# Two layers of feed-forwards around mixed dilated and neighbourhood attention

A Trainium2 kernel in raw Bass, and a series of changes to it. Each change is traced through the code, then its result is given.

Each of two layers runs a gated feed-forward, a mixer with dilated and neighbourhood heads, and a second feed-forward. The fp32 operands of the weight products are split into an upper float32r part and a lower remainder (`w_hi`/`w_lo`, `a_hi`/`a_lo`), and the tensor engine forms three products of these parts in PSUM. Weights stream through a ring of `RING` = 3 `raw` slots; the scalar engine mostly writes the upper parts and the vector engine the lower ones. At the start the first two weight units and the four transposed input groups are split in smaller pieces, so that products can begin early. All order between the engines comes from counting semaphores such as `part_hi`, `part_lo`, `xT_done`, `xT_hi`, `xT_lo` and `split_free`.

## The inputs

The reference program's inputs, by name, type and shape:

~~~text
x: float32 [1, 256, 1024]
ffn1_norm: float32 [2, 1024]
ffn1_w_up: float32 [2, 1024, 5632]
ffn1_w_down: float32 [2, 2816, 1024]
mix_norm: float32 [2, 1024]
w_in: float32 [2, 1024, 5888]
na_rel_bias: float32 [2, 8, 15, 31]
w_branch_a: float32 [2, 256, 1024]
w_branch_b: float32 [2, 512, 1024]
w_out: float32 [2, 1024, 1024]
ffn2_norm: float32 [2, 1024]
ffn2_w_up: float32 [2, 1024, 5632]
ffn2_w_down: float32 [2, 2816, 1024]
final_norm: float32 [1024]
~~~

## The kernel

This version passes the check below. Parts that the changes do not touch are left out, as marked.

~~~python
from contextlib import ExitStack
import concourse.bass as bass
import numpy as np
from concourse import mybir
ALU = mybir.AluOpType
ACT = mybir.ActivationFunctionType
F32 = mybir.dt.float32
F32R = mybir.dt.float32r
BF16 = mybir.dt.bfloat16
P = 128
SEQ = 256
TT = SEQ // P
D = 1024
KT = D // P
DEPTH = 2
D_FF = 2816
HD = 64
HALF = HD // 2
DIL_PATTERNS = ((128, 1), (512, 4), (2048, 16))
GROUPS = len(DIL_PATTERNS)
GROUP_HEADS = 4
DIL_HEADS = GROUPS * GROUP_HEADS
NA_HEADS = 8
HEADS = DIL_HEADS + NA_HEADS
GRID_W = 64
NA_COLS = 16
REL_ROWS, REL_COLS = 15, 31
DIL_W = DIL_HEADS * HD
STRIDE = DIL_PATTERNS[1][1]
RUN = SEQ // STRIDE
assert all(d % STRIDE == 0 for _, d in DIL_PATTERNS[1:]) and P % RUN == 0
NA_W = NA_HEADS * HD
NA_AT = 3 * DIL_W
GATE_AT = NA_AT + 3 * NA_W
EPS = 1e-6
NEG_INF = -1e30
NB = 512
GAP = 1920
UNIT = 2048
RING = 3
FC = 256
CHUNKS = D_FF // FC
F_UNITS = 3 * CHUNKS
M_UNITS = 30
L_UNITS = 2 * F_UNITS + M_UNITS
F1_AT, M_AT, F2_AT = 0, F_UNITS, F_UNITS + M_UNITS
assert F_UNITS % RING == 0 and M_UNITS % RING == 0
PHASES = 3
PAIRS = HEADS // 2
DIL_PAIRS = DIL_HEADS // 2
NA_BLOCKS = GRID_W // NA_COLS
NA_KCOLS = 2 * NA_COLS
ROWS_N = SEQ // GRID_W
NA_KEYS = ROWS_N * NA_KCOLS
NA_Q = SEQ // NA_BLOCKS
QUARTER = P // 4
REL_SPAN = 2 * ROWS_N - 1
STRIP = (REL_SPAN - 1) * REL_COLS + NA_KCOLS + NA_COLS
NA_KINDS = 3
KIND = (0, 1, 1, 2)
assert NA_COLS * NA_HEADS == P and NA_KEYS == P and 2 * NA_Q == P and NA_BLOCKS == 2 * TT
V_AT, VC_AT, NQ_AT, G_AT, BA_AT, BB_AT, O_AT = 6, 8, 9, 15, 23, 24, 26
PROJ_CHUNKS = 12
QK_CHUNKS = (0, 1, 2, 5, 6)
Y_AT = 22
C_MASK = 0
C_BLOCK = C_MASK + TT * SEQ
C_NAMASK = C_BLOCK + (GROUPS - 1) * P
C_COS = C_NAMASK + GRID_W
C_SIN = C_COS + TT * HALF
C_IDENT = C_SIN + TT * HALF
C_ALL = C_IDENT + P
def chunk_steps(i):
    if i < 4:
        return (2 * i, 2 * i + 1)
    if i == 4:
        return (VC_AT,)
    return (NQ_AT + 2 * (i - 5), NQ_AT + 2 * (i - 5) + 1)
def step_chunk(m):
    for i in range(PROJ_CHUNKS):
        if m in chunk_steps(i):
            return i, chunk_steps(i).index(m)
    return None, 0
SCORES_AT = {9: (0,), 10: (1,), 11: (2, 3), 13: (4, 5), 16: (6, 7), 18: (8, 9)}
TURN_AT = {10: 0, 11: 1, 12: 2, 14: 4, 17: 6, 19: 8}
TURN_MID = {12: 3, 14: 5, 17: 7, 19: 9}
VALUES_AT = {12: (1,), 13: (2, 3), 16: (4, 5), 18: (6, 7), 20: (8, 9)}
VALUES_MID = {10: (0,)}
MIX_AT = 19
def first_of(p):
    return p if p < 2 else p // 2 * 2
def end_of(p):
    return p + 1 if p < 2 else p // 2 * 2 + 2
def build(nc, x_in, gains, w_up, w_down, w_in, rel_bias, w_a, w_b, w_out, consts, out):
    bias_rows = nc.dram_tensor("bias_rows", [DEPTH, P, NA_HEADS, TT, NA_KEYS], F32, kind="Internal").ap()
    bias_strips = nc.dram_tensor("bias_strips", [DEPTH, P, STRIP], F32, kind="Internal").ap()
    bias_kinds = nc.dram_tensor("bias_kinds", [P, NA_KINDS, DEPTH, REL_SPAN * NA_KCOLS], F32, kind="Internal").ap()
    v_rows = nc.dram_tensor("v_rows", [DEPTH, SEQ, NA_W], F32, kind="Internal").ap()
    with ExitStack() as ctx:
        def sb(name, shape, dt=F32):
            return ctx.enter_context(nc.sbuf_tensor(name, shape, dt))
        def sem(name):
            return ctx.enter_context(nc.semaphore(name))
# ... lines 104 to 146 left out
        flat_probs = probs[:, :, :, :].rearrange("p a t k -> p (a t k)")
        def blocks(flat, i):
            return flat[:, i * NB:(i + 1) * NB].rearrange("p (b s) -> p b s", b=2)
        u_low, u_sum, tanh_u, v_low = (blocks(flat_gates, 4 + i) for i in range(4))
# ... lines 151 to 165 left out
        banks = [ctx.enter_context(nc.psum_tensor(f"banks{i}", [P, 2, NB], F32)) for i in range(4)]
        bank = [banks[i // 2][:, i % 2, :] for i in range(8)]
        U_BANKS, V_BANKS = banks[0], banks[1]
        TR = (2, 3, 4, 6)
        ROWS = 7
        ACC = ((4, 5), (6, 7))
        PROJ = ((0, 1), (4, 5))
        SC = (6, 7)
        PT, OB = 2, 3
        YT = (6, 7, 2)
        BANK_A = ((0, 1), (6, 7))
        BANK_B = ((4, 2), (5, 3))
        MT = (0, 1)
# ... lines 179 to 185 left out
        gainT_ready = sem("gainT_ready")
        bias_spread = [sem(f"bias_spread{l}") for l in range(DEPTH)]
        strips_written = sem("strips_written")
        na_mask_loaded = sem("na_mask_loaded")
        kinds_loaded = sem("kinds_loaded")
        kinds_masked = sem("kinds_masked")
        kinds_written = sem("kinds_written")
        v_written = sem("v_written")
        v_near_loaded = sem("v_near_loaded")
        bias_loaded = sem("bias_loaded")
        raw_arrived = [sem(f"raw_arrived{i}") for i in range(RING)]
        hi_done = sem("hi_done")
        first_arrived = sem("first_arrived")
        part_arrived = [sem(f"part_arrived{h}") for h in range(4)]
        part_hi = sem("part_hi")
        part_lo = sem("part_lo")
        lo_done = sem("lo_done")
        split_free = sem("split_free")
        x_updated = sem("x_updated")
        xg_ready = sem("xg_ready")
        xT_done = sem("xT_done")
        xT_hi = sem("xT_hi")
        xT_lo = sem("xT_lo")
        squares_done = sem("squares_done")
        pool_chain = sem("pool_chain")
        end_mean = sem("end_mean")
        numbers_set = sem("numbers_set")
        rstd_ready = sem("rstd_ready")
        rows_turned = sem("rows_turned")
        rows_ready = sem("rows_ready")
        u_low_done = sem("u_low_done")
# ... lines 217 to 263 left out
        GROUP_END = ((0, 0), (0, 1), (1, 0), (1, 1))
        LAST = DEPTH * PHASES
        def groups(ph):
            return GROUP_END if ph == LAST else GROUP4
        def residues(rows):
            return rows.rearrange("(j r) d -> r j d", r=STRIDE)
        def stream_part(tile, r):
            at = r * RUN % P
            return tile[at:at + RUN, r * RUN // P, :]
        def yT_parts(yT, j):
            src = bank[YT[j]][:, :].rearrange("p (f s) -> p f s", f=2)
            if j == 0:
                return [(yT[:, 0:2, :], src)]
            return [(by_residue(yT[:, 2 * j + f, :]), by_block(src[:, f, :])) for f in range(2)]
        def keys(h):
            return SEQ if h < GROUP_HEADS else P
        def head_part(flat, h, t):
            at = h % 4 * SEQ + t * P
            return flat[:, at:at + P]
        def score_at(h, t):
            return t * SEQ if h < GROUP_HEADS else h // 2 % 2 * SEQ + t * P
        def probs_part(h, t):
            return probs[:, h % 2, t, :] if h < GROUP_HEADS else head_part(flat_probs, h, t)
        def product_at(h, t):
            return ((h // 2 % 2 if h >= GROUP_HEADS else 0) * 2 * TT + h % 2 * TT + t) * HD
        def turned_bank(h):
            if keys(h) == SEQ:
                return bank[PT + h % 2][:, 0:SEQ * TT]
            return bank[PT][:, h % 2 * SEQ:(h % 2 + 1) * SEQ]
        def first_key_col(c):
            return min(max(c * NA_COLS - NA_COLS // 2, 0), GRID_W - NA_KCOLS)
        def by_block(flat):
            return flat.rearrange("p (c g s) -> p g c s", c=NA_BLOCKS, s=NA_COLS // STRIDE)
        def by_residue(flat):
            return flat.rearrange("p (g c s) -> p g c s", c=NA_BLOCKS, s=NA_COLS // STRIDE)
        def unit_used(eng, l, at, u, c=None):
            n = l * L_UNITS + at + u + 1 + RING
            eng.wait_ge(split_free, n if c is None else n + c * 3)
        def load_x(eng, g):
            t, n = GROUP4[g]
            runs = x[:, t, n * NB:(n + 1) * NB]
            for i in range(P // RUN):
                r = t * (P // RUN) + i
                eng.dma_start(runs[i * RUN:(i + 1) * RUN, :], residues(x_in)[r, :, n * NB:(n + 1) * NB]).then_inc(x_loaded[g], 16)
        def x_ready(eng, ph, g):
            if ph == 0:
                eng.wait_ge(x_loaded[g], 16 * P // RUN)
            else:
                eng.wait_ge(x_updated, (ph - 1) * 4 + g + 1)
# ... lines 313 to 315 left out
            def unit(n, slot, parts):
                sp.wait_ge(lo_done, n + 1)
                for dst, src in parts(raw[slot]):
                    sp.dma_start(dst, src).then_inc(raw_arrived[slot], 16)
            def up_unit(f, l, c, a):
                src = w_up[f].rearrange("l (k p) n -> l p k n", p=P)
                def parts(place):
                    to = place[:, :].rearrange("p (k n) -> p k n", n=FC)
                    for h in range(2):
                        cols = src[:, :, 4 * h:4 * h + 4, a * D_FF:(a + 1) * D_FF]
                        yield to[:, 4 * h:4 * h + 4, :], cols[l, :, :, bass.ts(c, FC)]
                return parts
            def rows_unit(w, l, k0):
                src = w.rearrange("l (k p) n -> l p k n", p=P)
                def parts(place):
                    for j in range(2):
                        yield place[:, j * D:(j + 1) * D], src[l, :, k0 + j, :]
                return parts
            def down_unit(f, l, c):
                rows = w_down[f].rearrange("l (k p) n -> l k p n", p=P)
                def parts(place):
                    for j in range(2):
                        yield place[:, j * D:(j + 1) * D], rows[l, c * 2 + j, :, :]
                return parts
            def cols_unit(l, c0, a):
                src = w_in.rearrange("l (k p) n -> l p k n", p=P)
                def parts(place):
                    to = place[:, :].rearrange("p (k n) -> p k n", n=NB)
                    for j in range(2):
                        k = 4 * a + 2 * j
                        yield to[:, 2 * j:2 * j + 2, :], src[l, :, k:k + 2, c0:c0 + NB]
                return parts
# ... lines 348 to 350 left out
                def parts(place):
                    to = place[:, :].rearrange("p (k n) -> p k n", n=NB)
                    for j in range(2):
                        c0 = j * DIL_W + g * w
                        yield to[:, :, j * w:(j + 1) * w], src[l, :, 4 * a:4 * a + 4, c0:c0 + w]
                return parts
            def last_v_unit(l):
                src = w_in.rearrange("l (k p) n -> l p k n", p=P)
                c0 = 2 * DIL_W + NB
                def parts(place):
                    to = place[:, :].rearrange("p (k n) -> p k n", n=DIL_W - NB)
                    for j in range(2):
                        yield to[:, 4 * j:4 * j + 4, :], src[l, :, 4 * j:4 * j + 4, c0:NA_AT]
                return parts
            def first_part(a, h):
                src = w_up[0].rearrange("l (k p) n -> l p k n", p=P)
                to = raw[a][:, :].rearrange("p (k n) -> p k n", n=FC)
                for k in (4 * h, 4 * h + 2):
                    arrived = first_arrived if (a, k) == (0, 0) else part_arrived[2 * a + h]
                    sp.dma_start(to[:, k:k + 2, :], src[0, :, k:k + 2, a * D_FF:a * D_FF + FC]).then_inc(arrived, 16)
# ... lines 371 to 509 left out
        def _(act):
# ... lines 511 to 524 left out
            def transposed_hi(ph, g):
                t, n = GROUP4[g]
                act.wait_ge(xT_done, ph * 4 + g + 1)
                for j in range(4):
                    k = 4 * n + j
                    upper = act.activation(a_hi[:, k, t * P:(t + 1) * P], bank[TR[g]][:, j * P:(j + 1) * P], ACT.Copy,
                                           scale=gainT[:, ph * KT + k:ph * KT + k + 1])
                upper.then_inc(xT_hi, 1)
            def sum_squares(ph, g):
                t, n = groups(ph)[g]
                x_ready(act, ph, g)
                if g >= 2:
                    act.wait_ge(squares_done, ph * 4 + g - 1)
                act.activation(squares[:, g % 2 * NB:(g % 2 + 1) * NB], x[:, t, n * NB:(n + 1) * NB], ACT.Square,
                               scale=(1 if ph == LAST else 2) * D ** -0.5,
                               accum_out=half_sums[:, n, t:t + 1]).then_inc(squares_done, 1)
# ... lines 541 to 557 left out
            def next_hi(l, f, at):
                if f == 0 or l < DEPTH - 1:
                    hi(l, at, F_UNITS)
            def feed_forward(l, f, at):
# ... lines 562 to 567 left out
                def u_lower(c):
                    if isinstance(c, int) and c == 0:
                        unit_used(act, l, at, 0)
                    else:
                        unit_used(act, l, at, -1, c)
                    act.activation(u_low, U_BANKS[:, :, SEQ:2 * SEQ], ACT.Copy).then_inc(u_low_done, 1)
                def v_lower(c):
                    if isinstance(c, int) and c == 0:
                        unit_used(act, l, at, 1)
                    else:
                        unit_used(act, l, at, 0, c)
                    act.activation(v_low, V_BANKS[:, :, SEQ:2 * SEQ], ACT.Copy).then_inc(v_low_done, 1)
                def tanh(c):
                    act.wait_ge(u_scaled, ff * CHUNKS + c + 1)
                    act.activation(tanh_u, u_sum, ACT.Tanh).then_inc(tanh_done, 1)
                def hT_upper(c, dst):
                    act.wait_ge(hT_done, ff * CHUNKS + c + 1)
                    act.activation(dst, hT, ACT.Copy).then_inc(hT_hi_done, 1)
                u_lower(0)
                hi(l, at, 3)
                v_lower(0)
                act.wait_ge(rows_turned, ff + 1)
                act.activation(half_rstd_rows, bank[ROWS][:, 0:SEQ], ACT.Copy).then_inc(rows_ready, 1)
                hi(l, at, 4)
                tanh(0)
# ... lines 593 to 607 left out
            def mixer(l):
                ph = l * PHASES + 1
                input_begin(l, ph, M_AT)
                for m in range(M_UNITS):
# ... lines 612 to 616 left out
                    if i is not None and chunk_steps(i)[-1] == m - 1:
# ... lines 618 to 621 left out
                        for t in range(TT):
# ... lines 623 to 627 left out
                            if i >= 8:
                                g0 = (i - 8) * NB
                                act.activation(gates[:, t, g0:g0 + NB], src[:, :], ACT.Tanh,
                                               scale=half_rstd[:, t:t + 1]).then_inc(gates_done, 1)
                                continue
                            w = NB
# ... lines 634 to 637 left out
                            else:
                                dst = qk_raw[:, t, :]
                            act.activation(dst, src[:, 0:w], ACT.Copy, scale=rstd[:, t:t + 1]).then_inc(proj_read, 1)
                    for p in SCORES_AT.get(m, ()):
                        for hh in range(2):
# ... lines 643 to 649 left out
                    for j, i in enumerate(QK_CHUNKS):
                        if m == chunk_steps(i)[-1] + 2:
                            act.wait_ge(qkT_done, l * 5 + j + 1)
                            for s in range(2):
# ... lines 654 to 660 left out
                                if i == 5:
# ... lines 662 to 665 left out
                                    continue
                                act.activation(dst, ft, ACT.Copy, scale=HD ** -0.5 if is_q else 1.0).then_inc(qkT_read, 1)
                    if m == MIX_AT:
                        act.wait_ge(mix_exp_in, l + 1)
                        act.activation(mix_e[:, :, :], mix_d[:, :, :], ACT.Exp).then_inc(mix_exp, 1)
                    if m == Y_AT:
                        for j in range(3):
                            act.wait_ge(yT_done, l * 3 + j + 1)
                            for dst, src in yT_parts(yT_hi, j):
                                half = act.activation(dst, src, ACT.Copy)
                            half.then_inc(yT_hi_done, 1)
                    if m == O_AT - 1:
                        for g, (t, n) in enumerate(GROUP4):
                            act.wait_ge(mT_done, l * 4 + g + 1)
                            act.activation(a_hi[:, 4 * n:4 * n + 4, t * P:(t + 1) * P],
                                           bank[MT[g % 2]][:, :].rearrange("p (k s) -> p k s", k=4),
                                           ACT.Copy).then_inc(mT_hi, 1)
            def first_quarter_hi(q):
                act.wait_ge((first_arrived, part_arrived[0])[q], 16)
                part = slice(q * NB, (q + 1) * NB)
                act.activation(w_hi[0][:, part], raw[0][:, part], ACT.Copy).then_inc(part_hi, 1)
            def first_hi(a, h):
                act.wait_ge(part_arrived[2 * a + h], 32)
                half = act.activation(w_hi[a][:, h * D:(h + 1) * D], raw[a][:, h * D:(h + 1) * D], ACT.Copy)
                half.then_inc(part_hi if h == 0 else hi_done, 1)
            act.wait_ge(warm_set, 1)
            act.activation(credits[:, 2 * RING:2 * RING + 1], warm[:, 0:1], ACT.Copy)
            act.wait_ge(gainT_ready, 1)
            transposed_hi(0, 0)
            transposed_hi(0, 1)
            first_quarter_hi(0)
            first_quarter_hi(1)
            first_hi(1, 0)
            sum_squares(0, 0)
            transposed_hi(0, 2)
            sum_squares(0, 1)
            first_hi(0, 1)
            transposed_hi(0, 3)
            first_hi(1, 1)
            sum_squares(0, 2)
            sum_squares(0, 3)
            act.dma_start(cst[:, 0:C_IDENT], consts[:, 0:C_IDENT]).then_inc(consts_loaded, 16)
            for l in range(DEPTH):
                feed_forward(l, 0, F1_AT)
                mixer(l)
                feed_forward(l, 1, F2_AT)
            for t in range(TT):
                for n in range(2):
                    sum_squares(LAST, 2 * t + n)
                act.wait_ge(rstd_ready, LAST + t + 1)
                act.wait_ge(xg_ready, 2 * t + 1)
                act.activation(xg[:, t, 0:NB], xg[:, t, 0:NB], ACT.Copy, scale=rstd[:, t:t + 1]).then_inc(left_ready, 1)
                act.wait_ge(left_ready, t + 1)
                act.wait_ge(result_ready, t + 1)
                r = t * P // RUN + 1
# ... lines 721 to 723 left out
        def _(dve):
# ... lines 725 to 727 left out
            def lo(l, at, u, c=None):
                slot = (at + u) % RING
                n = l * L_UNITS + at + u
                if c is not None:
                    n = n + c * 3
                dve.wait_ge(hi_done, n + 1)
                dve.tensor_tensor(w_lo[slot][:, :], raw[slot][:, :], w_hi[slot][:, :].bitcast(F32),
                                  ALU.subtract).then_inc(lo_done, 1)
            def update(l, ph, end, g):
                t, n = groups(ph)[g]
# ... lines 738 to 742 left out
                factor = 0.5 if (ph - 1) % PHASES == 1 else half_rstd[:, t:t + 1]
                dve.scalar_tensor_tensor(part, bank[ACC[t][n]][:, :], factor, part, ALU.mult, ALU.add).then_inc(x_updated, 1)
            def scaled(g):
                t, n = groups(LAST)[g]
                dve.wait_ge(x_updated, (LAST - 1) * 4 + g + 1)
                dve.tensor_tensor(xg[:, t, n * NB:(n + 1) * NB], x[:, t, n * NB:(n + 1) * NB],
                                  gain[:, n * NB:(n + 1) * NB], ALU.mult).then_inc(xg_ready, 1)
            def transposed_lo(ph, g):
                t, n = GROUP4[g]
                dve.wait_ge(xT_hi, ph * 4 + g + 1)
                for j in range(4):
                    k = 4 * n + j
                    lower = dve.scalar_tensor_tensor(a_lo[:, k, t * P:(t + 1) * P], bank[TR[g]][:, j * P:(j + 1) * P],
                                                     gainT[:, ph * KT + k:ph * KT + k + 1],
                                                     a_hi[:, k, t * P:(t + 1) * P].bitcast(F32), ALU.mult, ALU.subtract)
                lower.then_inc(xT_lo, 1)
            def input_groups(l, ph, at):
                update(l, ph, at, 0)
# ... lines 761 to 770 left out
            def end_groups(l):
                dve.wait_ge(gain_loaded, 16)
                for t in range(TT):
# ... lines 774 to 782 left out
                    dve.tensor_scalar(xg[:, t, NB:2 * NB], xg[:, t, NB:2 * NB], rstd[:, t:t + 1], None,
                                      ALU.mult).then_inc(result_ready, 1)
            def next_lo(l, f, at):
                if f == 0 or l < DEPTH - 1:
                    lo(l, at, F_UNITS)
            def feed_forward(l, f, at):
# ... lines 789 to 792 left out
                def u_add(c):
                    dve.wait_ge(u_low_done, ff * CHUNKS + c + 1)
                    dve.tensor_tensor(u_sum, U_BANKS[:, :, 0:SEQ], u_low, ALU.add).then_inc(u_read, 1)
                def u_scale(c):
                    dve.wait_ge(u_read, ff * CHUNKS + c + 1)
                    dve.tensor_tensor(u_sum, u_sum, half_rstd_rows.unsqueeze(1).to_broadcast([P, 2, SEQ]),
                                      ALU.mult).then_inc(u_scaled, 1)
                def gate(c):
                    dve.wait_ge(tanh_done, ff * CHUNKS + c + 1)
                    dve.scalar_tensor_tensor(tanh_u, tanh_u, 1.0, u_sum, ALU.add, ALU.mult).then_inc(gated_done, 1)
                def v_add(c):
                    dve.wait_ge(v_low_done, ff * CHUNKS + c + 1)
                    dve.tensor_tensor(v_low, V_BANKS[:, :, 0:SEQ], v_low, ALU.add).then_inc(v_read, 1)
                def product(c):
                    dve.wait_ge(v_read, ff * CHUNKS + c + 1)
                    dve.wait_ge(gated_done, ff * CHUNKS + c + 1)
                    dve.tensor_tensor(hT, tanh_u, v_low, ALU.mult).then_inc(hT_done, 1)
                def hT_lower(c, dst, upper):
                    dve.wait_ge(hT_hi_done, ff * CHUNKS + c + 1)
                    dve.tensor_tensor(dst, hT, upper.bitcast(F32), ALU.subtract).then_inc(hT_lo_done, 1)
                lo(l, at, 2)
                u_add(0)
# ... lines 815 to 854 left out
            def probs_turned(l, p):
# ... lines 856 to 866 left out
                at = p % 2 * 2 * SEQ
                dve.tensor_copy(flat_probsT[:, at:at + 2 * SEQ], bank[PT][:, :]).then_inc(probsT_read, 2)
            def masked(l, h):
                hh = h % 2
# ... lines 871 to 892 left out
                dve.wait_ge(scores_read, l * HEADS + h + 1)
                dve.tensor_scalar(neg_top[:, h, :], top[:, h, :], -1.0, None, ALU.mult).then_inc(neg_top_done, 1)
            def products_read(l, p):
                at = product_at(2 * p, 0)
                src = bank[OB][:, at:at + 2 * TT * HD].rearrange("p (h t d) -> p h t d", h=2, t=TT)
                if p < DIL_PAIRS:
                    dve.wait_ge(pv_done, l * HEADS + 2 * end_of(p))
                    dve.tensor_copy(o_dil[:, 2 * p:2 * p + 2, :, :], src).then_inc(o_read, 1)
                    return
                j = p - DIL_PAIRS
                dve.wait_ge(o_read, l * PAIRS + p)
                dve.reciprocal(rden[:, :, :], den[:, 2 * p:2 * p + 2, :]).then_inc(rden_done, 1)
                dve.wait_ge(rden_done, l * (PAIRS - DIL_PAIRS) + j + 1)
                dve.wait_ge(pv_done, l * HEADS + 2 * end_of(p))
                at = GROUP_HEADS * HD + 2 * j * HD
                dst = y[:, :, at:at + 2 * HD].rearrange("p t (h d) -> p h t d", h=2)
                dve.tensor_tensor(dst, src, rden[:, :, :].unsqueeze(3).to_broadcast([P, 2, TT, HD]),
                                  ALU.mult).then_inc(o_read, 1)
            def mix_weights(l):
                n = [0]
                tops = top[:, 0:DIL_HEADS, :].rearrange("p (g h) t -> p g (h t)", g=GROUPS)
                dens = den[:, 0:DIL_HEADS, :].rearrange("p (g h) t -> p g (h t)", g=GROUPS)
                def chained(ins):
                    ins.then_inc(mix_chain, 1)
                    n[0] += 1
                    dve.wait_ge(mix_chain, l * 6 + n[0])
# ... lines 919 to 921 left out
                dve.tensor_tensor(mix_d[:, :, :], tops, peak.unsqueeze(1).to_broadcast([P, GROUPS, GROUP_HEADS * TT]),
                                  ALU.subtract).then_inc(mix_exp_in, 1)
                dve.wait_ge(mix_exp, l + 1)
                chained(dve.tensor_tensor(mix_d[:, :, :], mix_e[:, :, :], dens, ALU.mult))
# ... lines 926 to 928 left out
                dve.tensor_tensor(mix_d[:, :, :], mix_e[:, :, :],
                                  mix[:, 4, :].unsqueeze(1).to_broadcast([P, GROUPS, GROUP_HEADS * TT]),
                                  ALU.mult).then_inc(mix_ready, 1)
            def merge(l):
                dve.wait_ge(a_read, l * 4 + 4)
                for g, (t, n) in enumerate(GROUP4):
# ... lines 935 to 940 left out
                    dve.scalar_tensor_tensor(from_b, gates[:, t, D + n * NB:D + (n + 1) * NB], 1.0,
                                             bank[BANK_B[t][n]][:, :], ALU.add, ALU.mult).then_inc(b_read, 1)
                    if g >= 2:
                        merged_lo(l, g - 2)
                    dve.wait_ge(b_read, l * 4 + g + 1)
                    part = merged[:, t, n * NB:(n + 1) * NB]
                    dve.tensor_tensor(part, part, from_b, ALU.add).then_inc(merged_done, 1)
            def mixer(l):
                ph = l * PHASES + 1
                input_groups(l, ph, M_AT)
                dve.wait_ge(consts_loaded, 16)
                for m in range(M_UNITS):
# ... lines 953 to 982 left out
                    if m == BA_AT:
                        dve.wait_ge(gates_done, l * 8 + 8)
                        for g, (t, n) in enumerate(GROUP4):
                            if g < 3:
                                dve.wait_ge(a_done, l * 3 + g + 1)
                            else:
                                unit_used(dve, l, M_AT, BA_AT)
                            dve.scalar_tensor_tensor(merged[:, t, n * NB:(n + 1) * NB], gates[:, t, n * NB:(n + 1) * NB], 1.0,
                                                     bank[BANK_A[t][n]][:, :], ALU.add, ALU.mult).then_inc(a_read, 1)
            def merged_lo(l, g):
                t, n = GROUP4[g]
                dve.wait_ge(mT_hi, l * 4 + g + 1)
                dve.tensor_tensor(a_lo[:, 4 * n:4 * n + 4, t * P:(t + 1) * P],
                                  bank[MT[g % 2]][:, :].rearrange("p (k s) -> p k s", k=4),
                                  a_hi[:, 4 * n:4 * n + 4, t * P:(t + 1) * P].bitcast(F32),
                                  ALU.subtract).then_inc(mT_lo, 1)
            def first_quarter_lo(q):
                dve.wait_ge(part_hi, q + 1)
                part = slice(q * NB, (q + 1) * NB)
                dve.tensor_tensor(w_lo[0][:, part], raw[0][:, part], w_hi[0][:, part].bitcast(F32),
                                  ALU.subtract).then_inc(part_lo, 1)
            def first_lo(a, h):
                part = slice(h * D, (h + 1) * D)
                if h == 0:
                    dve.wait_ge(part_hi, 3)
                else:
                    dve.wait_ge(hi_done, a + 1)
                half = dve.tensor_tensor(w_lo[a][:, part], raw[a][:, part], w_hi[a][:, part].bitcast(F32), ALU.subtract)
                half.then_inc(part_lo if h == 0 else lo_done, 1)
            dve.wait_ge(gain_turned, 1)
            dve.tensor_copy(gainT[:, :], bank[5][:, 0:LAST * KT]).then_inc(gainT_ready, 1)
            dve.wait_ge(gainT_ready, 1)
            transposed_lo(0, 0)
            transposed_lo(0, 1)
            first_quarter_lo(0)
            first_quarter_lo(1)
            first_lo(1, 0)
            transposed_lo(0, 2)
            first_lo(0, 1)
            transposed_lo(0, 3)
            first_lo(1, 1)
            for l in range(DEPTH):
                feed_forward(l, 0, F1_AT)
                mixer(l)
                feed_forward(l, 1, F2_AT)
            end_groups(DEPTH - 1)
        @block.tensor
        def _(pe):
            def product(dst, s_hi, s_lo, m_hi, m_lo, start, stop):
                pe.matmul(dst, s_hi, m_hi, start=start, stop=False)
                pe.matmul(dst, s_hi, m_lo, start=False, stop=False)
                return pe.matmul(dst, s_lo, m_hi, start=False, stop=stop)
            def split_ready(l, at, u, c=None):
                n = l * L_UNITS + at + u
                if c is not None:
                    n = n + c * 3
                pe.wait_ge(lo_done, n + 1 + RING)
# ... lines 1040 to 1047 left out
            def rows(slot, s_hi, s_lo, k0, t, n, dst, start, stop):
                for j in range(2):
                    at = j * D + n * NB
                    mm = product(dst[:, :], s_hi[:, k0 + j, t * P:(t + 1) * P], s_lo[:, k0 + j, t * P:(t + 1) * P],
                                 w_hi[slot][:, at:at + NB], w_lo[slot][:, at:at + NB], start and j == 0, stop and j == 1)
                return mm
            def spin(n):
                for _ in range(n):
                    pe.matmul(bank[7][:, :], warm[:, 0:P], warm[:, :], start=True, stop=True)
            def input_transposes(ph, g):
                t, n = GROUP4[g]
                x_ready(pe, ph, g)
                for j in range(4):
                    c = n * NB + j * P
                    tr = pe.transpose(bank[TR[g]][:, j * P:(j + 1) * P], x[:, t, c:c + P], ident)
                tr.then_inc(xT_done, 1)
            def input_products(l, ph, at, part):
                for a in range(2):
                    split_ready(l, at, a)
                    for t in range(TT):
                        pe.wait_ge(xT_lo, ph * 4 + 2 * a + t + 1)
                        part(a, t, (0, 1))
                        if a == 0:
                            input_transposes(ph, t + 2)
                        part(a, t, (2, 3))
            def up(slot, pair, ks, between=None, blocks=(0, 1)):
                for b in blocks:
                    if b == 1 and between is not None:
                        between()
                    for k in ks:
                        at = k * FC + b * P
                        w = w_hi[slot][:, at:at + P]
                        both = a_both[:, k, :, :].rearrange("p h s -> p (h s)")
                        if k == 0:
                            mm = pe.matmul(pair[:, b, :], w, both, start=True, stop=False)
                        mm = pe.matmul(pair[:, b, 0:SEQ], w_lo[slot][:, at:at + P], a_hi[:, k, :], start=False, stop=False)
                        if k > 0:
                            mm = pe.matmul(pair[:, b, :], w, both, start=False, stop=k == KT - 1)
                return mm
            FIRST, SECOND = range(0, KT // 2), range(KT // 2, KT)
            def turn_rows(l, ph):
                pe.wait_ge(rstd_ready, ph + 1)
                for t in range(TT):
                    tr = pe.transpose(bank[ROWS][:, t * P:(t + 1) * P], half_rstd[:, t:t + 1].to_broadcast([P, P]), ident)
                tr.then_inc(rows_turned, 1)
            def first_products(l, ph, at):
                if ph == 0:
                    for g in range(1, 3):
                        input_transposes(0, g)
                        spin(5)
                    pe.wait_ge(xT_lo, 2)
                    for b in range(2):
                        for q in range(2):
                            pe.wait_ge(part_lo, q + 1)
                            up(0, U_BANKS, (2 * q, 2 * q + 1), blocks=(b,))
                    input_transposes(0, 3)
                    pe.wait_ge(part_lo, 3)
                else:
                    split_ready(l, at, 0)
                    pe.wait_ge(xT_lo, ph * 4 + 2)
                    up(0, U_BANKS, FIRST, lambda: input_transposes(ph, 2))
                    input_transposes(ph, 3)
                    split_ready(l, at, 1)
                up(1, V_BANKS, FIRST)
                split_ready(l, at, 0)
                pe.wait_ge(xT_lo, ph * 4 + 4)
                up(0, U_BANKS, SECOND).then_inc(split_free, 1)
                if ph > 0:
                    turn_rows(l, ph)
                split_ready(l, at, 1)
                up(1, V_BANKS, SECOND).then_inc(split_free, 1)
                if ph == 0:
                    turn_rows(l, ph)
            def feed_forward(l, f, at):
# ... lines 1122 to 1124 left out
                def down(c, slot, s_hi, s_lo, start):
                    pe.wait_ge(hT_lo_done, done + c + 1)
                    for g, (t, n) in enumerate(GROUP4):
                        mm = rows(slot, s_hi, s_lo, 0, t, n, bank[ACC[t][n]], start, False)
                    mm.then_inc(split_free, 1)
                def up_pair(c):
                    split_ready(l, at, -1, c)
                    pe.wait_ge(u_read, done + c)
                    up(2, U_BANKS, range(KT)).then_inc(split_free, 1)
                    split_ready(l, at, 0, c)
                    pe.wait_ge(v_read, done + c)
                    up(0, V_BANKS, range(KT)).then_inc(split_free, 1)
                first_products(l, ph, at)
                def chunk(c, first):
                    up_pair(c)
                    split_ready(l, at, 1, c)
                    down(c - 1, 1, hT_hi, hT_lo, first)
# ... lines 1142 to 1146 left out
                def group(slot, s_hi, s_lo, g, stop):
                    t, n = order[g]
                    return rows(slot, s_hi, s_lo, 0, t, n, bank[ACC[t][n]], False, stop)
# ... lines 1150 to 1155 left out
                for g in range(2):
                    group(2, last_hT_hi, last_hT_lo, g, True).then_inc(acc_done, 1)
                next_transposes(ph + 1, 0)
                group(1, hT_hi, hT_lo, 3, False).then_inc(split_free, 1)
                next_transposes(ph + 1, 1)
                group(2, last_hT_hi, last_hT_lo, 2, True).then_inc(acc_done, 1)
                group(2, last_hT_hi, last_hT_lo, 3, True).then_inc(split_free, 1)
            def next_transposes(ph, g):
                if ph < LAST:
                    input_transposes(ph, g)
# ... lines 1166 to 1193 left out
                        h = 2 * p + hh
                        rows_ = slice(hh * HD, (hh + 1) * HD)
                        k0 = t * P if keys(h) == P else 0
                        mm = pe.matmul(bank[SC[hh]][:, score_at(h, t):score_at(h, t) + keys(h)], qT[rows_, p, t * P:(t + 1) * P],
                                       kT[rows_, p, k0:k0 + keys(h)], start=True, stop=True)
                        if t == TT - 1:
                            mm.then_inc(scores_done, 1)
            def turn_probs(l, h):
                pe.wait_ge(exp_done, l * HEADS + h + 1)
                if h >= 2:
                    pe.wait_ge(probsT_read, l * HEADS + h // 2 * 2)
                if h == 3:
                    pe.wait_ge(o_read, l * PAIRS + 1)
                for k in range(keys(h) // P):
                    for t in range(TT):
                        part = probs_part(h, t)[:, k * P:(k + 1) * P]
                        tr = pe.transpose(turned_bank(h)[:, k * SEQ + t * P:k * SEQ + (t + 1) * P], part, ident)
                tr.then_inc(probsT_done, 1)
            def times_v(l, h):
                p, hh = h // 2, h % 2
                if hh == 0:
                    pe.wait_ge(probsT_read, l * HEADS + h + 2)
                    if p >= 1:
                        pe.wait_ge(o_read, l * PAIRS + first_of(p))
                    if p < DIL_PAIRS:
                        pe.wait_ge(proj_read, l * 16 + 10)
                    else:
                        pe.wait_ge(v_near_loaded, (l + 1) * 16 * NA_BLOCKS)
                if p >= DIL_PAIRS:
                    d0 = (h - DIL_HEADS) * HD
                    for c in range(NA_BLOCKS):
                        t, b = c // 2, c % 2
                        at = product_at(h, t)
                        for i in range(2):
                            q0 = c * NA_Q + i * QUARTER
                            part = slice(b * NA_Q + i * QUARTER, b * NA_Q + (i + 1) * QUARTER)
                            mm = pe.matmul(bank[OB][part, at:at + HD], head_part(flat_probsT, h, t)[:, q0 - t * P:q0 - t * P + QUARTER],
                                           v_near[:, c, d0:d0 + HD], start=True, stop=True)
                    mm.then_inc(pv_done, 1)
                    return
                for t in range(TT):
                    kts = range(TT) if keys(h) == SEQ else (t,)
                    at = product_at(h, t)
                    for k in kts:
                        for b in range(4):
                            part = slice(b * QUARTER, (b + 1) * QUARTER)
                            turned = probsT[:, hh, k, t * P:(t + 1) * P] if keys(h) == SEQ else head_part(flat_probsT, h, t)
                            mm = pe.matmul(bank[OB][part, at:at + HD], turned[:, b * QUARTER:(b + 1) * QUARTER],
                                           v[:, k, h * HD:(h + 1) * HD], start=k == kts[0], stop=k == kts[-1])
                mm.then_inc(pv_done, 1)
            def mixer(l):
                ph = l * PHASES + 1
                def first_chunk(a, t, js):
                    mm = cols((M_AT + a) % RING, t, a, bank[PROJ[0][t]], a == 0, a == 1, js)
                    if js[-1] < 3:
                        return
                    if t == 1:
                        mm.then_inc(split_free, 1)
                    elif a == 1:
                        mm.then_inc(proj_done, 1)
# ... lines 1254 to 1263 left out
                for m in range(2, O_AT):
                    slot = (M_AT + m) % RING
                    if m == Y_AT:
                        pe.wait_ge(y_dil_done, l + 1)
                        pe.wait_ge(o_read, l * PAIRS + PAIRS)
                        for j in range(3):
                            for f in range(2):
# ... lines 1271 to 1276 left out
                    if i is not None:
# ... lines 1278 to 1287 left out
                        for t in range(TT):
# ... lines 1289 to 1292 left out
                            for q in range(2):
# ... lines 1294 to 1299 left out
                                if (t, q) == (0, 0):
# ... lines 1301 to 1303 left out
                                    for p in SCORES_AT.get(m, ()):
                                        pe.wait_ge(qkT_read, l * 10 + (2 * (p // 2) + 2 if p < DIL_PAIRS else 10))
                                        if p >= 1:
                                            pe.wait_ge(scores_read, l * HEADS + 2 * first_of(p))
                                        scores(l, p)
                                    if m in TURN_AT:
# ... lines 1310 to 1339 left out
                def group(j, g, start, stop):
                    t, n = GROUP4[g]
                    return rows((M_AT + O_AT + j) % RING, a_hi, a_lo, 2 * j, t, n, bank[ACC[t][n]], start, stop)
# ... lines 1343 to 1358 left out
                for g in range(2):
                    group(3, g, False, True).then_inc(acc_done, 1)
                input_transposes(ph + 1, 0)
                group(2, 3, False, False).then_inc(split_free, 1)
# ... lines 1363 to 1375 left out
_INS = ["ffn1_w_up", "ffn1_w_down", "ffn2_w_up", "ffn2_w_down", "w_in", "na_rel_bias", "w_branch_a", "w_branch_b", "w_out"]
# ... lines 1377 to 1399 left out
def kernel(**inputs):
# ... lines 1401 to 1408 left out
    ap = {name: nc.dram_tensor(f"{name}_dram", a.shape, F32, kind="ExternalInput").ap() for name, a in arrays.items()}
    out = nc.dram_tensor("out_dram", (SEQ, D), F32, kind="ExternalOutput").ap()
# ... lines 1411 to 1415 left out
~~~

## The check

Each version is built for the chip and then run in the instruction-level simulator with its race detector on. The run must end, and the outputs must be finite and agree with the reference within bounds. A version can fail by a data race (a PSUM bank conflict among them), a semaphore race, a deadlock, NaN or inf, wrong values, a read of memory that it has not written, or a refusal by the build. The simulator fills memory that was never written with NaN and refuses most reads of bytes that still belong to an earlier tile.

## Change 1, to the kernel above

~~~diff
--- before.py
+++ after.py
@@ -198,6 +198,8 @@
         first_arrived = sem("first_arrived")
         part_arrived = [sem(f"part_arrived{h}") for h in range(4)]
         part_hi = sem("part_hi")
+        quarter_hi = sem("quarter_hi")
+        pair_lo = sem("pair_lo")
         part_lo = sem("part_lo")
         lo_done = sem("lo_done")
         split_free = sem("split_free")
@@ -680,10 +682,9 @@
                             act.activation(a_hi[:, 4 * n:4 * n + 4, t * P:(t + 1) * P],
                                            bank[MT[g % 2]][:, :].rearrange("p (k s) -> p k s", k=4),
                                            ACT.Copy).then_inc(mT_hi, 1)
-            def first_quarter_hi(q):
-                act.wait_ge((first_arrived, part_arrived[0])[q], 16)
-                part = slice(q * NB, (q + 1) * NB)
-                act.activation(w_hi[0][:, part], raw[0][:, part], ACT.Copy).then_inc(part_hi, 1)
+            def second_quarter_hi():
+                act.wait_ge(part_arrived[0], 16)
+                act.activation(w_hi[0][:, NB:2 * NB], raw[0][:, NB:2 * NB], ACT.Copy).then_inc(part_hi, 1)
             def first_hi(a, h):
                 act.wait_ge(part_arrived[2 * a + h], 32)
                 half = act.activation(w_hi[a][:, h * D:(h + 1) * D], raw[a][:, h * D:(h + 1) * D], ACT.Copy)
@@ -693,15 +694,14 @@
             act.wait_ge(gainT_ready, 1)
             transposed_hi(0, 0)
             transposed_hi(0, 1)
-            first_quarter_hi(0)
-            first_quarter_hi(1)
+            second_quarter_hi()
+            sum_squares(0, 0)
             first_hi(1, 0)
-            sum_squares(0, 0)
             transposed_hi(0, 2)
-            sum_squares(0, 1)
             first_hi(0, 1)
             transposed_hi(0, 3)
             first_hi(1, 1)
+            sum_squares(0, 1)
             sum_squares(0, 2)
             sum_squares(0, 3)
             act.dma_start(cst[:, 0:C_IDENT], consts[:, 0:C_IDENT]).then_inc(consts_loaded, 16)
@@ -996,15 +996,27 @@
                                   bank[MT[g % 2]][:, :].rearrange("p (k s) -> p k s", k=4),
                                   a_hi[:, 4 * n:4 * n + 4, t * P:(t + 1) * P].bitcast(F32),
                                   ALU.subtract).then_inc(mT_lo, 1)
+            def first_quarter_hi():
+                dve.wait_ge(first_arrived, 16)
+                dve.tensor_copy(w_hi[0][:, 0:NB], raw[0][:, 0:NB]).then_inc(quarter_hi, 1)
+            def pair_of_two_lo(g, h):
+                t, n = GROUP4[g]
+                dve.wait_ge(xT_hi, g + 1)
+                for j in (2 * h, 2 * h + 1):
+                    k = 4 * n + j
+                    lower = dve.scalar_tensor_tensor(a_lo[:, k, t * P:(t + 1) * P], bank[TR[g]][:, j * P:(j + 1) * P],
+                                                     gainT[:, k:k + 1], a_hi[:, k, t * P:(t + 1) * P].bitcast(F32),
+                                                     ALU.mult, ALU.subtract)
+                lower.then_inc(pair_lo if h == 0 else xT_lo, 1)
             def first_quarter_lo(q):
-                dve.wait_ge(part_hi, q + 1)
+                dve.wait_ge((quarter_hi, part_hi)[q], 1)
                 part = slice(q * NB, (q + 1) * NB)
                 dve.tensor_tensor(w_lo[0][:, part], raw[0][:, part], w_hi[0][:, part].bitcast(F32),
                                   ALU.subtract).then_inc(part_lo, 1)
             def first_lo(a, h):
                 part = slice(h * D, (h + 1) * D)
                 if h == 0:
-                    dve.wait_ge(part_hi, 3)
+                    dve.wait_ge(part_hi, 2)
                 else:
                     dve.wait_ge(hi_done, a + 1)
                 half = dve.tensor_tensor(w_lo[a][:, part], raw[a][:, part], w_hi[a][:, part].bitcast(F32), ALU.subtract)
@@ -1012,10 +1024,13 @@
             dve.wait_ge(gain_turned, 1)
             dve.tensor_copy(gainT[:, :], bank[5][:, 0:LAST * KT]).then_inc(gainT_ready, 1)
             dve.wait_ge(gainT_ready, 1)
-            transposed_lo(0, 0)
-            transposed_lo(0, 1)
+            first_quarter_hi()
             first_quarter_lo(0)
+            pair_of_two_lo(0, 0)
+            pair_of_two_lo(1, 0)
             first_quarter_lo(1)
+            pair_of_two_lo(0, 1)
+            pair_of_two_lo(1, 1)
             first_lo(1, 0)
             transposed_lo(0, 2)
             first_lo(0, 1)
~~~

The upper split of `w_hi[0][:, 0:NB]` moves from the scalar to the vector engine under `quarter_hi`, the first two groups' lower splits become pairs, and `part_hi` counts and `sum_squares` order shift. Two things are to be checked: whether each `part_hi` threshold in `first_quarter_lo` and `first_lo` matches the increments before it, and whether `xT_lo` reaches 2 only after all of `a_lo` for both groups.

On the scalar engine `second_quarter_hi` raises `part_hi` to 1 and `first_hi(1, 0)` raises it to 2. `first_quarter_lo(0)` waits for `quarter_hi` at 1, raised by the vector engine's own `tensor_copy` of columns 0 to 511 behind `first_arrived` at 16. `first_quarter_lo(1)` waits for `part_hi` at 1 and `first_lo(1, 0)` for 2. Each threshold names the writer of the part subtracted, and the arrival of `raw` is inherited through that writer.

For groups 0 and 1, half h = 0 writes steps 0 and 1 and raises `pair_lo`; half h = 1 writes steps 2 and 3 and raises `xT_lo`. Both h = 0 calls come earlier, and the Trainium skill, page "PSUM — Partial Sum Buffer", gives this engine a strict FIFO queue. So `xT_lo` at 2 follows all eight writes. Each pair waits for `xT_hi` at `g + 1`, after the scalar engine's reads of that bank.

`sum_squares` keeps its order 0 to 3, so its `squares_done` waits for 1 and 2 are met. In `first_products`, `turn_rows` needs `rstd_ready` only behind the `SECOND` products.

Verdict: it passes the check.

Result: the version passed the check.

## Change 2, on top of change 1

~~~diff
--- before.py
+++ after.py
@@ -1107,14 +1107,15 @@
                 tr.then_inc(rows_turned, 1)
             def first_products(l, ph, at):
                 if ph == 0:
-                    for g in range(1, 3):
-                        input_transposes(0, g)
-                        spin(5)
+                    input_transposes(0, 1)
+                    spin(7)
+                    pe.wait_ge(pair_lo, 2)
+                    pe.wait_ge(part_lo, 1)
+                    up(0, U_BANKS, (0, 1))
+                    input_transposes(0, 2)
                     pe.wait_ge(xT_lo, 2)
-                    for b in range(2):
-                        for q in range(2):
-                            pe.wait_ge(part_lo, q + 1)
-                            up(0, U_BANKS, (2 * q, 2 * q + 1), blocks=(b,))
+                    pe.wait_ge(part_lo, 2)
+                    up(0, U_BANKS, (2, 3))
                     input_transposes(0, 3)
                     pe.wait_ge(part_lo, 3)
                 else:
~~~

The tensor engine now starts the first `U_BANKS` products after `pair_lo` and one `part_lo`, and issues the transposes of group 2 between the two product halves. Two things are to be checked: whether `pair_lo` at 2 and `part_lo` at 1 cover every column of `a_both` and `w_hi[0]`/`w_lo[0]` that steps 0 and 1 read, and whether the delayed `input_transposes(0, 2)` waits on nothing that needs its own `xT_done`.

`up(0, U_BANKS, (0, 1))` reads weight columns from `k * FC + b * P`; for k and b of 0 and 1 these are columns 0 to 511. `first_quarter_lo(0)` writes `w_lo[0][:, 0:NB]` as the first increment of `part_lo`, after `quarter_hi` has signalled the same columns of `w_hi[0]`. From `a_both` the `up` call reads steps 0 and 1 of both token tiles. `pair_of_two_lo(0, 0)` and `pair_of_two_lo(1, 0)` write these in `a_lo`, one `pair_lo` each, behind `xT_hi` at 1 and 2. Both counts cover the reads, and steps 2 and 3 stay behind `xT_lo` at 2 and `part_lo` at 2.

`pair_lo` at 2 needs `xT_done` at 2, which `input_transposes(0, 1)` gives before the wait. On the scalar engine `second_quarter_hi` and `first_hi(1, 0)` stand ahead of `transposed_hi(0, 2)`, so neither `xT_lo` at 2 nor `part_lo` at 3 needs the third group. `input_transposes(0, 2)` waits only for its own `x_loaded` and writes bank 4, while the products accumulate in banks 0 and 1, each opened once by its k = 0 `start=True`.

Verdict: it passes the check.

Result: the version passed the check.

## Change 3, on top of change 2

~~~diff
--- before.py
+++ after.py
@@ -199,6 +199,7 @@
         part_arrived = [sem(f"part_arrived{h}") for h in range(4)]
         part_hi = sem("part_hi")
         quarter_hi = sem("quarter_hi")
+        pair_hi = sem("pair_hi")
         pair_lo = sem("pair_lo")
         part_lo = sem("part_lo")
         lo_done = sem("lo_done")
@@ -685,6 +686,14 @@
             def second_quarter_hi():
                 act.wait_ge(part_arrived[0], 16)
                 act.activation(w_hi[0][:, NB:2 * NB], raw[0][:, NB:2 * NB], ACT.Copy).then_inc(part_hi, 1)
+            def pair_of_two_hi(g, h):
+                t, n = GROUP4[g]
+                act.wait_ge(xT_done, g + 1)
+                for j in (2 * h, 2 * h + 1):
+                    k = 4 * n + j
+                    upper = act.activation(a_hi[:, k, t * P:(t + 1) * P], bank[TR[g]][:, j * P:(j + 1) * P], ACT.Copy,
+                                           scale=gainT[:, k:k + 1])
+                upper.then_inc(pair_hi if h == 0 else xT_hi, 1)
             def first_hi(a, h):
                 act.wait_ge(part_arrived[2 * a + h], 32)
                 half = act.activation(w_hi[a][:, h * D:(h + 1) * D], raw[a][:, h * D:(h + 1) * D], ACT.Copy)
@@ -692,8 +701,9 @@
             act.wait_ge(warm_set, 1)
             act.activation(credits[:, 2 * RING:2 * RING + 1], warm[:, 0:1], ACT.Copy)
             act.wait_ge(gainT_ready, 1)
-            transposed_hi(0, 0)
-            transposed_hi(0, 1)
+            for g in range(2):
+                pair_of_two_hi(g, 0)
+                pair_of_two_hi(g, 1)
             second_quarter_hi()
             sum_squares(0, 0)
             first_hi(1, 0)
@@ -1024,9 +1034,9 @@
             dve.wait_ge(gain_turned, 1)
             dve.tensor_copy(gainT[:, :], bank[5][:, 0:LAST * KT]).then_inc(gainT_ready, 1)
             dve.wait_ge(gainT_ready, 1)
+            pair_of_two_lo(0, 0)
             first_quarter_hi()
             first_quarter_lo(0)
-            pair_of_two_lo(0, 0)
             pair_of_two_lo(1, 0)
             first_quarter_lo(1)
             pair_of_two_lo(0, 1)
~~~

The first two upper splits on the scalar engine are cut into pairs that increment `pair_hi` and `xT_hi`, and `pair_of_two_lo(0, 0)` moves ahead of `first_quarter_hi`. Two things are to be checked: whether the `xT_hi` wait in `pair_of_two_lo` covers the `a_hi` columns it reads, and whether `xT_hi` keeps the count that later waits expect while `pair_hi` has no waiter.

`pair_of_two_lo(0, 0)` reads steps 0 and 1 of `a_hi` behind `dve.wait_ge(xT_hi, g + 1)`, a wait for 1. On the scalar engine `pair_of_two_hi(0, 0)` writes steps 0 and 1 under `pair_hi`, then `pair_of_two_hi(0, 1)` writes steps 2 and 3 and its last instruction raises `xT_hi`. That queue is strict FIFO, so `xT_hi` at 1 follows all four writes and all four reads of bank 2. At 2 the same holds for group 1 and bank 3, so in these splits the two engines never read one of these banks together.

`xT_hi` still rises once per group: the second pairs make it 1 and 2, `transposed_hi(0, 2)` and `transposed_hi(0, 3)` make it 3 and 4. `transposed_lo` waits for `ph * 4 + g + 1`, which is 3 and 4 here. `pair_hi` climbs to 2, and a count that nobody awaits holds nothing up.

The moved call delays `first_quarter_hi` until `xT_hi` is 1. Reaching that needs `gainT_ready` and `xT_done` at 1, neither of which waits for a weight split, so no circle forms.

Verdict: it passes the check.

Result: the version passed the check.

## Change 4, on top of change 2

~~~diff
--- before.py
+++ after.py
@@ -1016,7 +1016,7 @@
             def first_lo(a, h):
                 part = slice(h * D, (h + 1) * D)
                 if h == 0:
-                    dve.wait_ge(part_hi, 2)
+                    dve.wait_ge(part_hi, 3)
                 else:
                     dve.wait_ge(hi_done, a + 1)
                 half = dve.tensor_tensor(w_lo[a][:, part], raw[a][:, part], w_hi[a][:, part].bitcast(F32), ALU.subtract)
~~~

The `part_hi` count that `first_lo` waits for when `h == 0` goes from 2 to 3. Two things are to be checked: whether the increments of `part_hi` by `second_quarter_hi` and `first_hi` reach the count awaited, and whether `part_lo` reaches the 3 that `first_products` awaits before `up(1, V_BANKS, FIRST)`.

In the version it starts from, quarter 0 is split on the vector engine under `quarter_hi`. `part_hi` is raised by `second_quarter_hi` to 1 and by `first_hi(1, 0)`, the one call with h = 0, to 2. `first_hi(0, 1)` and `first_hi(1, 1)` raise `hi_done` instead. The total is 2, and `first_lo(1, 0)` now waits for 3, so the vector engine stops there for good.

`part_lo` is raised by `first_quarter_lo(0)` and `first_quarter_lo(1)` to 2; the third increment belongs to the stopped `first_lo(1, 0)`. The tensor engine issues the first `U_BANKS` products and `input_transposes(0, 3)`, then parks at `pe.wait_ge(part_lo, 3)` before `up(1, V_BANKS, FIRST)`.

The scalar engine does not break the hold. It has all four groups' `xT_done`, so it finishes its splits and squares and enters `feed_forward`. There `u_lower(0)` waits for `split_free` at 4, an increment that comes from `up(0, U_BANKS, SECOND)`, behind the tensor engine's parked wait. Nothing ahead of it in its queue raises `part_hi` again.

Verdict: it deadlocks.

Result: the version deadlocked.

~~~text
DeadlockException: Deadlock detected!
simulate(): machine quiescent with 50 timeline(s) still parked — deadlock:
  core 0 I-2190: parked on SemWait { wait: SyncWait { sync_type: semaphore, id: 130, ant_name: Some("part_hi"), wait_mode: sem_ge_imm, wait_value: Some(3), wait_reg: None }, receive_overhead_ns: 7 }
  core 0 I-2192: parked on DeviceAcquire { device: Engine { engine: DVE, component: WAIT_STAGE }, role: OTHER, parts: DeviceParts { mask: 65535, mode: 0 } }
  core 0 I-2193: parked on DeviceAcquire { device: Engine { engine: DVE, component: WAIT_STAGE }, role: OTHER, parts: DeviceParts { mask: 65535, mode: 0 } }
  core 0 I-2194: parked on DeviceAcquire { device: Engine { engine: DVE, component: WAIT_STAGE }, role: OTHER, parts: DeviceParts { mask: 65535, mode: 0 } }
[cut]
~~~

## Change 5, to the kernel above

~~~diff
--- before.py
+++ after.py
@@ -1004,7 +1004,7 @@
             def first_lo(a, h):
                 part = slice(h * D, (h + 1) * D)
                 if h == 0:
-                    dve.wait_ge(part_hi, 3)
+                    dve.wait_ge(part_hi, 2)
                 else:
                     dve.wait_ge(hi_done, a + 1)
                 half = dve.tensor_tensor(w_lo[a][:, part], raw[a][:, part], w_hi[a][:, part].bitcast(F32), ALU.subtract)
~~~

The `part_hi` count that `first_lo` waits for when `h == 0` goes from 3 to 2. Two things are to be checked: whether `part_hi` at 2 implies that `first_hi(1, 0)` has written the half of `w_hi[1]` that `first_lo(1, 0)` reads, and whether that same wait orders the read of `raw[1]` after its `part_arrived[2]` transfers.

The scalar engine raises `part_hi` three times, in this order: `first_quarter_hi(0)` to 1, `first_quarter_hi(1)` to 2, `first_hi(1, 0)` to 3. The first two write `w_hi[0]` only. So the count 2 is reached before the copy into `w_hi[1][:, 0:D]`, and `first_lo(1, 0)`, which reads that half, may run ahead of its writer.

`first_lo(1, 0)` also reads `raw[1]` columns 0 to 1023. These arrive through two transfers of `first_part(1, 0)`, steps 0 and 1 and steps 2 and 3, each adding 16 to `part_arrived[2]`. The Trainium skill, page "DMA: Bandwidth & Descriptors", says that only the full count means the data has landed. `first_hi(1, 0)` waits for 32, but the vector engine waits on `part_hi` alone and inherited that order only through the third increment.

At 2 nothing orders the read of `raw[1]` after either transfer. This fault comes ahead of the one on `w_hi[1]`: `raw[1]` is the subtraction's first input, and the scalar copy is itself held until both transfers land. The read races with the DMA writes.

Verdict: it fails with a data race.

Result: the version failed with a data race.

~~~text
RaceCondition: Single-core race (core 0)
READ(raw1) without proper synchronization with prior op WRITE(raw1) that updates part_arrived2 to 16, but this READ only waited on part_arrived2 >= 0. The prior op is SDMA packets on HWDGE queue of SP (qSPDynamicHW) engines 0,1,2,3,4,5,6,7,8,9,10,11,12,13,14,15 (#6 on engine 0).
Prior Instruction I-58 :  SP DMACopy out=[dt.float32@raw1_set:[[2048, 128], [256, 2], [1, 256]]] in=[dt.float32@ffn1_w_up_dram_set+2816:[[5632, 128], [720896, 2], [1, 256]]] queue=qSPDynamicHW mode=Copy oob_is_err=True cce_op=AluOpType.bypass single_packet=False ant_dge_precooked=True  update:S[part_arrived2]+=16
[cut]
~~~
